# A change to a kernel

A Trainium2 kernel in Tile. Each change is traced through the code before it is run; then its result is given, and at the end why.

## The inputs

From the reference program:

~~~python
D_MODEL = 1024
BATCH = 1
SEQ = 512
DEPTH = 1
CHUNK = 64
CONV_WIDTH = D_MODEL // 2
CONV_GROUPS = 8
CONV_K = 3
ATTN_HEADS = 8
HEAD_DIM = 64
ATTN_WIDTH = ATTN_HEADS * HEAD_DIM
N_BRANCH = 2
Q_BLOCK = 128
FFN_HIDDEN = 2816
FFN_CONV_K = 3
EPS = 1e-6
IN_SPLITS = (CONV_WIDTH, CONV_WIDTH, CONV_WIDTH, ATTN_WIDTH, ATTN_WIDTH, ATTN_WIDTH, ATTN_HEADS, N_BRANCH * D_MODEL)
IN_WIDTH = sum(IN_SPLITS)
kernel_name = "hybrid_gated_conv_fox_convffn"
_drawn_inputs = setup_inputs
def setup_inputs(seed: int = 0) -> dict:
    key = jax.random.key(seed)
    ks = jax.random.split(key, 16)
    f32 = jnp.float32
    L = DEPTH
    x = jax.random.normal(ks[0], (BATCH, SEQ, D_MODEL), f32)
    norm_mix_g = 1.0 + 0.02 * jax.random.normal(ks[1], (L, D_MODEL), f32)
    w_in = jax.random.normal(ks[2], (L, D_MODEL, IN_WIDTH), f32) * D_MODEL ** -0.5
    b_f = 2.0 + 0.5 * jax.random.normal(ks[3], (L, ATTN_HEADS), f32)
    b_gate = 0.02 * jax.random.normal(ks[4], (L, N_BRANCH * D_MODEL), f32)
    conv_mix_w = jax.random.normal(ks[5], (L, CONV_K, CONV_WIDTH), f32) * CONV_K ** -0.5
    w_out_conv = jax.random.normal(ks[6], (L, CONV_WIDTH, D_MODEL), f32) * CONV_WIDTH ** -0.5
    w_out_attn = jax.random.normal(ks[7], (L, ATTN_WIDTH, D_MODEL), f32) * ATTN_WIDTH ** -0.5
    w_o = jax.random.normal(ks[8], (L, D_MODEL, D_MODEL), f32) * D_MODEL ** -0.5
    norm_ffn_g = 1.0 + 0.02 * jax.random.normal(ks[9], (L, D_MODEL), f32)
    w_up = jax.random.normal(ks[10], (L, D_MODEL, 2 * FFN_HIDDEN), f32) * D_MODEL ** -0.5
    conv_ffn_w = jax.random.normal(ks[11], (L, FFN_CONV_K, 2 * FFN_HIDDEN), f32) * FFN_CONV_K ** -0.5
    w_down = jax.random.normal(ks[12], (L, FFN_HIDDEN, D_MODEL), f32) * FFN_HIDDEN ** -0.5
    norm_f_g = 1.0 + 0.02 * jax.random.normal(ks[13], (D_MODEL,), f32)
    return {"x": x, "norm_mix_g": norm_mix_g, "w_in": w_in, "b_f": b_f, "b_gate": b_gate,
            "conv_mix_w": conv_mix_w, "w_out_conv": w_out_conv, "w_out_attn": w_out_attn,
            "w_o": w_o, "norm_ffn_g": norm_ffn_g, "w_up": w_up, "conv_ffn_w": conv_ffn_w,
            "w_down": w_down, "norm_f_g": norm_f_g}
def setup_inputs(seed=0):
    import zlib
    import numpy as np
    out = dict(_drawn_inputs(seed))
    spreads = {}
    factors = {'norm_mix_g': 2.673, 'b_gate': 8.0, 'norm_ffn_g': 11.562, 'norm_f_g': 7.506}
    for name, (base, spread) in spreads.items():
        noise = np.random.default_rng([zlib.crc32(name.encode()), seed]).standard_normal(out[name].shape)
        drawn = base * np.exp(spread * noise) if base else spread * noise
        out[name] = __import__('jax').numpy.asarray(drawn.astype(out[name].dtype))
    for name, factor in factors.items():
        out[name] = (out[name] * factor).astype(out[name].dtype)
    return out
~~~

## The kernel

This version passes the check below.

~~~python
from contextlib import ExitStack
import concourse.bass as bass
import concourse.tile as tile
from concourse import mybir
from concourse.masks import make_identity
from concourse._compat import with_exitstack
F32 = mybir.dt.float32
F32R = mybir.dt.float32r
AF = mybir.ActivationFunctionType
ALU = mybir.AluOpType
P = 128
D = 1024
S = 512
KB = D // P
NT = S // P
H = 8
HD = 64
CW = 512
FFN = 2816
NP = FFN // P
EPS = 1e-6
NWARM = 8
NPP = 4
NCT = 5
POOL_OUT = (1, 3, 5)
BIG = 1e30
G1, G2, GF, BG, CM, CF, BF = 0, 8, 16, 24, 40, 52, 184
ME, MO = 185, 186
NV = 187
VW = 4 * HD + H
WC = 2 * (S + H)
@with_exitstack
def block_kernel(ctx, tc, xT, vecs, wv, win, wmix, wo, wup, wdn, outT):
    nc = tc.nc
    PSUM = bass.MemoryType.PSUM
    cp = ctx.enter_context(tc.tile_pool(name="cp", bufs=1))
    wp = ctx.enter_context(tc.tile_pool(name="wp", bufs=2))
    ps = ctx.enter_context(tc.tile_pool(name="ps", bufs=1, space=PSUM))
    def bank(i, name):
        return ps.tile([P, S], F32, tag=f"b{i}", name=name)
    def ring(*ids):
        st = [0]
        def f(name):
            st[0] += 1
            return bank(ids[(st[0] - 1) % len(ids)], name)
        return f
    vec = cp.tile([P, NV], F32, tag="vec", name="vec")
    nc.gpsimd.dma_start(vec, vecs)
    def col(i):
        return vec[:, i : i + 1]
    ident = cp.tile([P, P], F32, tag="ident", name="ident")
    make_identity(nc, ident)
    ones = cp.tile([P, P], F32, tag="ones", name="ones")
    nc.vector.memset(ones, 1.0)
    strip = cp.tile([P, S], F32, tag="strip", name="strip")
    nc.gpsimd.memset(strip, 0.0)
    nc.gpsimd.affine_select(
        out=strip[:, 3 * P :],
        in_=strip[:, 3 * P :],
        compare_op=ALU.is_ge,
        fill=BIG,
        base=0,
        pattern=[[-1, P]],
        channel_multiplier=1,
    )
    warm = bank(7, "warm")
    for i in range(NWARM):
        nc.tensor.matmul(warm[:, :P], ones, ones, start=True, stop=True)
    def chunk(src, name, ncol=D):
        raw = wp.tile([P, WC], F32, tag="raw", name=f"raw_{name}", bufs=3)[:, :ncol]
        nc.sync.dma_start(raw, src)
        hi = wp.tile([P, WC], F32R, tag="whi", name=f"whi_{name}", bufs=2)[:, :ncol]
        lo = wp.tile([P, WC], F32R, tag="wlo", name=f"wlo_{name}", bufs=2)[:, :ncol]
        nc.scalar.activation(hi, raw, AF.Copy)
        nc.vector.tensor_sub(lo, raw, hi.bitcast(F32))
        return hi, lo
    def mm3(out, wh, wl, xh, xl, start, stop):
        nc.tensor.matmul(out, wh, xh, start=start, stop=False)
        nc.tensor.matmul(out, wl, xh, start=False, stop=False)
        nc.tensor.matmul(out, wh, xl, start=False, stop=stop)
    ex = cp.tile([P, NT], F32, tag="ex", name="ex")
    nc.gpsimd.memset(ex, -0.5)
    def rstd_of(sums, blocks, bc, bb, name):
        n = len(blocks)
        pc = bank(bc, f"pc_{name}")
        for i, sq in enumerate(sums):
            for t in range(n):
                nc.tensor.matmul(
                    pc[:, t : t + 1], sq[:, t * P : (t + 1) * P], ones[:, 0:1],
                    start=i == 0 and t == 0, stop=i == len(sums) - 1 and t == n - 1,
                )
        ms = cp.tile([P, NT], F32, tag="ms", name=f"ms_{name}", bufs=2)
        nc.vector.tensor_scalar(ms[:, :n], pc[:, :n], 1.0 / D, EPS, op0=ALU.mult, op1=ALU.add)
        rc = cp.tile([P, NT], F32, tag="rc", name=f"rc_{name}", bufs=2)
        nc.gpsimd.tensor_tensor(rc[:, :n], ms[:, :n], ex[:, :n], op=ALU.pow)
        dg = cp.tile([P, NT, P], F32, tag="dg", name=f"dg_{name}")
        for t in range(n):
            nc.vector.tensor_scalar_mul(dg[:, t, :], ident, rc[:, t : t + 1])
        pb = bank(bb, f"pb_{name}")
        nc.tensor.matmul(
            pb[:, : n * P], ones, dg.rearrange("p a b -> p (a b)")[:, : n * P], start=True, stop=True
        )
        return rc, pb
    def rstd_sb(pb, name):
        rb = cp.tile([P, S], F32, tag="rb", name=f"rb_{name}")
        nc.scalar.activation(rb, pb, AF.Copy)
        return rb
    ab = ExitStack()
    abp = ab.enter_context(tc.tile_pool(name="abp", bufs=1))
    xgh = abp.tile([P, KB, S], F32R, tag="xgh", name="xgh")
    xgl = abp.tile([P, KB, S], F32R, tag="xgl", name="xgl")
    oth = abp.tile([P, 4, S], F32R, tag="oth", name="oth")
    otl = abp.tile([P, 4, S], F32R, tag="otl", name="otl")
    ych = abp.tile([P, 4, S], F32R, tag="ych", name="ych")
    ycl = abp.tile([P, 4, S], F32R, tag="ycl", name="ycl")
    at = ExitStack()
    ap = at.enter_context(tc.tile_pool(name="ap", bufs=1, side="right"))
    def ct(name):
        return ap.tile([P, S], F32, tag="ct", name=name, bufs=NCT)
    vh = ap.tile([P, NT, 4, 3, HD], F32R, tag="vh", name="vh")
    vl = ap.tile([P, NT, 4, 3, HD], F32R, tag="vl", name="vl")
    for t in (vh, vl):
        nc.gpsimd.memset(t.bitcast(F32)[:, :, :, 1, :], 0.0)
    ssq = cp.tile([P, S], F32, tag="ssq", name="ssq1")
    pa = [bank(t, f"pa{t}") for t in range(NT)]
    pb_ = [bank(4 + t, f"pb{t}") for t in range(NT // 2)]
    pb = [pb_[t // 2][:, (t % 2) * 4 * HD : (t % 2 + 1) * 4 * HD] for t in range(NT)]
    xs2 = None
    for kb in range(KB):
        if kb % 2 == 0:
            xs2 = ap.tile([P, 2, S], F32, tag="qt" if kb < 4 else "ka", name=f"xs{kb}", bufs=2)
        xs = xs2[:, kb % 2, :]
        nc.sync.dma_start(xs, xT[:, kb, :])
        wh, wl = chunk(wv[kb], f"v{kb}", S + H)
        nc.scalar.activation(xgh[:, kb, :], xs, AF.Copy, scale=col(G1 + kb))
        nc.vector.scalar_tensor_tensor(
            xgl[:, kb, :], xs, col(G1 + kb), xgh.bitcast(F32)[:, kb, :], op0=ALU.mult, op1=ALU.subtract
        )
        if kb == 0:
            nc.scalar.activation(ssq, xs, AF.Square)
        else:
            sq = ap.tile([P, S], F32, tag="pp", name=f"sq{kb}", bufs=NPP)
            nc.scalar.activation(sq, xs, AF.Square)
            nc.gpsimd.tensor_add(ssq, ssq, sq)
        if kb == KB - 1:
            rc1, pb1 = rstd_of([ssq], range(NT), 6, 7, "n1")
            rb1 = rstd_sb(pb1, "n1")
        for t in range(NT):
            ts = slice(t * P, (t + 1) * P)
            xh, xl = xgh[:, kb, ts], xgl[:, kb, ts]
            mm3(pa[t][:, :VW], xh, xl, wh[:, :VW], wl[:, :VW], kb == 0, kb == KB - 1)
            mm3(pb[t], xh, xl, wh[:, VW:], wl[:, VW:], kb == 0 and t % 2 == 0, kb == KB - 1 and t % 2 == 1)
    fr = ap.tile([4 * H, S], F32R, tag="fr", name="fr")
    zn = ap.tile([P, NT, 4, H], F32, tag="zn", name="zn")
    for t in range(NT):
        src = pa[t][:, 4 * HD : VW].unsqueeze(1).to_broadcast([P, 4, H])
        nc.vector.tensor_scalar_mul(zn[:, t], src, rc1[:, t : t + 1])
    pz = bank(6, "pz")
    for t in range(NT):
        nc.tensor.transpose(
            pz[: 4 * H, t * P : (t + 1) * P], zn[:, t].rearrange("p a b -> p (a b)"), ident
        )
    def forget():
        n = 4 * H
        bf, me, mo = vec[:n, BF : BF + 1], vec[:n, ME : ME + 1], vec[:n, MO : MO + 1]
        z, e, o = ct("fz")[:n, :], ct("fe")[:n, :], ct("fo")[:n, :]
        nc.scalar.activation(e, pz[:n, :], AF.Abs, bias=bf)
        nc.scalar.activation(e, e, AF.Exp, scale=-1.0)
        nc.scalar.activation(e, e, AF.Ln, bias=1.0)
        nc.vector.tensor_scalar(z, pz[:n, :], bf, 0.0, op0=ALU.add, op1=ALU.min)
        nc.vector.tensor_sub(z, z, e)
        nc.gpsimd.memset(o, 1.0)
        nc.vector.tensor_tensor_scan(e, o, z, 0.0, op0=ALU.mult, op1=ALU.add)
        hi = ap.tile([n, S], F32R, tag="ct", name="fh", bufs=NCT)
        nc.scalar.activation(hi, e, AF.Copy)
        nc.vector.tensor_sub(e, e, hi.bitcast(F32))
        nc.vector.tensor_scalar_mul(e, e, mo)
        nc.vector.scalar_tensor_tensor(fr, hi.bitcast(F32), me, e, op0=ALU.mult, op1=ALU.add)
    forget()
    for t in range(NT):
        for g, (p, w) in enumerate(((pa[t], 4 * HD), (pb[t], 4 * HD))):
            src = p[:, :w].rearrange("p (a b c) -> p a b c", a=2, b=2)
            for e in range(2):
                pr = slice(2 * g, 2 * g + 2)
                nc.scalar.activation(vh[:, t, pr, 2 * e, :], src[:, :, e, :], AF.Copy, scale=rc1[:, t : t + 1])
                nc.vector.scalar_tensor_tensor(
                    vl[:, t, pr, 2 * e, :], src[:, :, e, :], rc1[:, t : t + 1],
                    vh.bitcast(F32)[:, t, pr, 2 * e, :], op0=ALU.mult, op1=ALU.subtract,
                )
    def proj(idx, name, evac, bank):
        st = {}
        def half(i):
            if i == 0:
                st["w"] = chunk(win[idx], name)
                st["p"] = bank(f"p_{name}")
            wh, wl = st["w"]
            for kb in range(4 * i, 4 * i + 4):
                ks = slice(kb * P, (kb + 1) * P)
                mm3(st["p"], wh[:, ks], wl[:, ks], xgh[:, kb, :], xgl[:, kb, :], kb == 0, kb == KB - 1)
            if i == 1:
                evac(st["p"])
        return [lambda: half(0), lambda: half(1)]
    QB = [ap.tile([P, 2, S], F32R, tag=f"qb{i}", name=f"qb{i}") for i in range(2)]
    KBt = [ap.tile([P, 2, S], F32R, tag=f"kb{i}", name=f"kb{i}") for i in range(2)]
    for t in (*QB, *KBt):
        nc.gpsimd.memset(t.bitcast(F32)[HD : HD + 4, :, :], 1.0)
    QT, KA = {}, {}
    def evac_qk(pr, isq):
        def f(p):
            nm = f"{'q' if isq else 'k'}{pr}"
            t = ct(f"t_{nm}")
            if isq:
                nc.vector.scalar_tensor_tensor(t, p, -(HD ** -0.5), rb1, op0=ALU.mult, op1=ALU.mult)
            else:
                nc.vector.tensor_mul(t, p, rb1)
            hi = ap.tile([P, S], F32R, tag="qkh", name=f"h_{nm}", bufs=1)
            lo = ap.tile([P, S], F32R, tag="qkl", name=f"l_{nm}", bufs=1)
            nc.scalar.activation(hi, t, AF.Copy)
            nc.vector.tensor_sub(lo, t, hi.bitcast(F32))
            a = ap.tile([P, 2, S], F32R, tag="qt" if isq else "ka", name=f"a_{nm}", bufs=2)
            b = (QB if isq else KBt)[pr % 2]
            (QT if isq else KA)[pr] = a
            for e in range(2):
                hs = slice(e * HD, (e + 1) * HD)
                def mv(dst, src):
                    nc.sync.dma_start(dst.bitcast(F32), src.bitcast(F32))
                mv(a[:HD, e, :], hi[hs, :])
                mv(a[HD:, e, :], (lo if isq else hi)[hs, :])
                mv(b[:HD, e, :], (hi if isq else lo)[hs, :])
                h = 2 * pr + e
                f0 = h + (2 * H if isq else 0)
                r = HD + (0 if isq else 2)
                mv(b[r : r + 2, e, :], fr[f0 : f0 + H + 1 : H, :])
        return f
    def taps(u, z, w):
        nc.scalar.activation(u, z, AF.Copy, scale=col(w + 2))
        nc.vector.scalar_tensor_tensor(
            u[:, 1:], z[:, : S - 1], col(w + 1), u[:, 1:], op0=ALU.mult, op1=ALU.add
        )
        nc.vector.scalar_tensor_tensor(
            u[:, 2:], z[:, : S - 2], col(w), u[:, 2:], op0=ALU.mult, op1=ALU.add
        )
    cst = {}
    def evac_cc(i):
        def f(p):
            cst[i] = ct(f"cc{i}")
            nc.vector.tensor_mul(cst[i], p, rb1)
        return f
    def evac_cin(i):
        def f(p):
            z, u = ct(f"z{i}"), ct(f"u{i}")
            nc.vector.tensor_mul(z, p, rb1)
            nc.gpsimd.tensor_mul(z, z, cst[i])
            taps(u, z, CM + 3 * i)
            cst[i] = u
        return f
    def evac_cb(i):
        def f(p):
            y = ct(f"y{i}")
            nc.vector.tensor_mul(y, p, rb1)
            nc.gpsimd.tensor_mul(y, y, cst[i])
            nc.scalar.activation(ych[:, i, :], y, AF.Copy)
            nc.vector.tensor_sub(ycl[:, i, :], y, ych.bitcast(F32)[:, i, :])
        return f
    PT, PA = {}, {}
    def scores(pr, e, qb):
        n = (qb + 1) * P
        nn = max(n, 256)
        qs = slice(qb * P, (qb + 1) * P)
        s = bank_s(f"s{pr}{e}{qb}")
        nc.tensor.matmul(s[:, :nn], QT[pr][:, e, qs], KA[pr][:, e, :nn], start=True, stop=False)
        nc.tensor.matmul(
            s[:, :nn], QB[pr % 2][: HD + 4, e, qs], KBt[pr % 2][: HD + 4, e, :nn], start=False, stop=True
        )
        m = ap.tile([P, 4], F32, tag="m", name=f"m{pr}{e}{qb}", bufs=6)
        nc.vector.tensor_tensor_reduce(
            s[:, :n], s[:, :n], strip[:, S - n :], 1.0, 3.0e38, ALU.add, ALU.min, m[:, 0:1]
        )
        pt = ap.tile([P, S], F32, tag="pp", name=f"pp{pr}{e}{qb}", bufs=NPP)
        nc.scalar.activation(
            pt[:, :n], s[:, :n], AF.Exp, scale=-1.0, bias=m[:, 0:1], accum_out=m[:, 1:2]
        )
        nc.vector.reciprocal(m[:, 2:3], m[:, 1:2])
        nc.gpsimd.tensor_scalar(pt[:, :n], pt[:, :n], m[:, 2:3], 0.0, op0=ALU.mult, op1=ALU.add)
        PA[pr, e, qb] = pt
    def transp(pr, e, qb):
        n = (qb + 1) * P
        half, r = qb // 2, qb % 2
        if r == 0:
            PT[pr, e, half] = [
                ap.tile([P, 2 * half + 2, 2 * P], F32R, tag=f"pt{x}{half}", name=f"pt{x}{pr}{e}{half}", bufs=2) for x in "hl"
            ]
        th, tl = PT[pr, e, half]
        pt = PA.pop((pr, e, qb))
        tp = bank_t(f"tp{pr}{e}{qb}")
        for kb in range(qb + 1):
            ks = slice(kb * P, (kb + 1) * P)
            nc.tensor.transpose(tp[:, ks], pt[:, ks], ident)
        rs = slice(r * P, (r + 1) * P)
        src = tp[:, :n].rearrange("p (a b) -> p a b", b=P)
        nc.scalar.activation(th[:, : qb + 1, rs], src, AF.Copy)
        nc.vector.tensor_sub(tl[:, : qb + 1, rs], src, th.bitcast(F32)[:, : qb + 1, rs])
    def attend(pr, half):
        o = bank(7, f"o{pr}{half}")
        nk = 2 * half + 2
        for e in range(2):
            th, tl = PT.pop((pr, e, half))
            for kb in range(nk):
                cs = slice(P, 2 * P) if kb == nk - 1 else slice(0, 2 * P)
                wh = vh[:, kb, pr, e : e + 2, :].rearrange("p a b -> p (a b)")
                wl = vl[:, kb, pr, e : e + 2, :].rearrange("p a b -> p (a b)")
                mm3(
                    o[:, cs], wh, wl, th[:, kb, cs], tl[:, kb, cs],
                    e == 0 and kb == 0, e == 1 and kb == nk - 1,
                )
        hs = slice(half * 2 * P, (half + 1) * 2 * P)
        nc.scalar.activation(oth[:, pr, hs], o[:, : 2 * P], AF.Copy)
        nc.vector.tensor_sub(otl[:, pr, hs], o[:, : 2 * P], oth.bitcast(F32)[:, pr, hs])
    def run_all(fs):
        for f in fs:
            f()
    first = ring(7, 0, 1, 2)
    run_all(proj(12, "q0", evac_qk(0, True), first))
    run_all(proj(16, "k0", evac_qk(0, False), first))
    run_all(proj(13, "q1", evac_qk(1, True), first))
    run_all(proj(17, "k1", evac_qk(1, False), first))
    acc, bank_s, bank_t = ring(0, 1, 2), ring(3, 4), ring(5, 6)
    def conv(i):
        return (
            proj(4 + i, f"cc{i}", evac_cc(i), acc)
            + proj(8 + i, f"cin{i}", evac_cin(i), acc)
            + proj(i, f"cb{i}", evac_cb(i), acc)
        )
    def qk(pr):
        return proj(12 + pr, f"q{pr}", evac_qk(pr, True), acc) + proj(16 + pr, f"k{pr}", evac_qk(pr, False), acc)
    fill = conv(0) + qk(2) + conv(1) + qk(3) + conv(2) + conv(3)
    units = [(pr, e, qb) for pr in range(4) for hf in range(2) for qb in (2 * hf, 2 * hf + 1) for e in range(2)]
    LT, LA = 3, 5
    for i in range(max(len(units) + LA, len(fill))):
        if i < len(units):
            scores(*units[i])
        if i < len(fill):
            fill[i]()
        if 0 <= i - LT < len(units):
            transp(*units[i - LT])
        if 0 <= i - LA < len(units):
            pr, e, qb = units[i - LA]
            if e == 1 and qb % 2 == 1:
                attend(pr, qb // 2)
    at.close()
    acc = ring(*range(8))
    xp = ctx.enter_context(tc.tile_pool(name="xp", bufs=1, side="right"))
    x1 = xp.tile([P, KB, S], F32, tag="x1", name="x1")
    x1h = xp.tile([P, KB, S], F32R, tag="x1h", name="x1h")
    x1l = xp.tile([P, KB, S], F32R, tag="x1l", name="x1l")
    mg = ExitStack()
    mp = mg.enter_context(tc.tile_pool(name="mp", bufs=1))
    mh = mp.tile([P, KB, S], F32R, tag="mh", name="mh")
    ml = mp.tile([P, KB, S], F32R, tag="ml", name="ml")
    def mt(name):
        return mp.tile([P, S], F32, tag="mt", name=name, bufs=6)
    def evac_gate(idx, dst):
        def f(p):
            g = mt(f"g{idx}")
            nc.vector.tensor_mul(g, p, rb1)
            nc.scalar.activation(g, g, AF.Sigmoid, bias=col(BG + idx))
            dst.append(g)
        return f
    for j in range(KB):
        gs = []
        run_all(proj(20 + j, f"ga{j}", evac_gate(j, gs), acc))
        run_all(proj(28 + j, f"gb{j}", evac_gate(8 + j, gs), acc))
        wh, wl = chunk(wmix[j], f"mix{j}")
        yc, ya = acc(f"yc{j}"), acc(f"ya{j}")
        for pp, hh, ll, o in ((yc, ych, ycl, 0), (ya, oth, otl, 4)):
            for k in range(4):
                ks = slice((o + k) * P, (o + k + 1) * P)
                mm3(pp, wh[:, ks], wl[:, ks], hh[:, k, :], ll[:, k, :], k == 0, k == 3)
        a, b = gs
        nc.vector.tensor_mul(a, a, yc)
        nc.vector.tensor_mul(b, b, ya)
        nc.gpsimd.tensor_add(a, a, b)
        nc.scalar.activation(mh[:, j, :], a, AF.Copy)
        nc.vector.tensor_sub(ml[:, j, :], a, mh.bitcast(F32)[:, j, :])
    ssq2 = cp.tile([P, S], F32, tag="ssq", name="ssq2", bufs=1)
    def square_into(ssq, x, first, pool, name):
        if first:
            nc.scalar.activation(ssq, x, AF.Square)
        else:
            sq = pool.tile([P, S], F32, tag="sq", name=name, bufs=2)
            nc.scalar.activation(sq, x, AF.Square)
            nc.gpsimd.tensor_add(ssq, ssq, sq)
    def lead(srcs, names, xh, xl):
        w = [chunk(s, n) for s, n in zip(srcs, names)]
        p = [acc(f"p_{n}") for n in names]
        for kbs in (range(KB - 1), (KB - 1,)):
            for (wh, wl), q in zip(w, p):
                for kb in kbs:
                    ks = slice(kb * P, (kb + 1) * P)
                    mm3(q, wh[:, ks], wl[:, ks], xh[:, kb, :], xl[:, kb, :], kb == 0, kb == KB - 1)
        return p
    def block(src, name, xh, xl):
        wh, wl = chunk(src, name)
        q = acc(f"p_{name}")
        for kb in range(KB):
            ks = slice(kb * P, (kb + 1) * P)
            mm3(q, wh[:, ks], wl[:, ks], xh[:, kb, :], xl[:, kb, :], kb == 0, kb == KB - 1)
        return q
    po = None
    for j in range(KB):
        if j == 0:
            po = lead([wo[0], wo[1]], ["wo0", "wo1"], mh, ml)
        p = po[j] if j < 2 else block(wo[j], f"wo{j}", mh, ml)
        xr = mt(f"xr{j}")
        nc.sync.dma_start(xr, xT[:, j, :])
        nc.vector.tensor_add(x1[:, j, :], p, xr)
        nc.scalar.activation(x1h[:, j, :], x1[:, j, :], AF.Copy, scale=col(G2 + j))
        nc.vector.scalar_tensor_tensor(
            x1l[:, j, :], x1[:, j, :], col(G2 + j), x1h.bitcast(F32)[:, j, :],
            op0=ALU.mult, op1=ALU.subtract,
        )
        square_into(ssq2, x1[:, j, :], j == 0, mp, f"sq2_{j}")
    mg.close()
    ab.close()
    fp = ctx.enter_context(tc.tile_pool(name="fp", bufs=1))
    gh = fp.tile([P, NP, S], F32R, tag="gh", name="gh")
    gl = fp.tile([P, NP, S], F32R, tag="gl", name="gl")
    rb2 = None
    for j in range(NP):
        uu = []
        if j == 0:
            pu = lead([wup[0], wup[1]], ["up00", "up01"], x1h, x1l)
            _, pb2 = rstd_of([ssq2], range(NT), 6, 7, "n2")
            rb2 = rstd_sb(pb2, "n2")
            acc = ring(0, 1, 2, 3, 4, 5, 6, 7)
        for s_ in range(2):
            p = pu[s_] if j == 0 else block(wup[2 * j + s_], f"up{j}{s_}", x1h, x1l)
            z = fp.tile([P, S], F32, tag="fz", name=f"fz{j}{s_}", bufs=3)
            nc.vector.tensor_mul(z, p, rb2)
            u = fp.tile([P, S], F32, tag="fu", name=f"fu{j}{s_}", bufs=4)
            taps(u, z, CF + 3 * (2 * j + s_))
            uu.append(u)
        a, b = uu
        nc.scalar.activation(a, a, AF.Silu)
        nc.gpsimd.tensor_mul(a, a, b)
        nc.scalar.activation(gh[:, j, :], a, AF.Copy)
        nc.vector.tensor_sub(gl[:, j, :], a, gh.bitcast(F32)[:, j, :])
    ssq3 = cp.tile([P, S], F32, tag="ssq", name="ssq3")
    def down(j, c):
        k0 = 8 * c
        nk = min(8, NP - k0)
        wh, wl = chunk(wdn[j, :, k0 * P : (k0 + nk) * P], f"dn{j}{c}", nk * P)
        def f(p, ts):
            for k in range(nk):
                ks = slice(k * P, (k + 1) * P)
                kb = k0 + k
                mm3(p, wh[:, ks], wl[:, ks], gh[:, kb, ts], gl[:, kb, ts], kb == 0, kb == NP - 1)
        return f
    full = slice(0, S)
    for j in range(KB - 1):
        p = bank(j % 4, f"pd{j}")
        for c in range(3):
            down(j, c)(p, full)
        nc.vector.tensor_add(x1[:, j, :], p, x1[:, j, :])
        square_into(ssq3, x1[:, j, :], j == 0, fp, f"sq3_{j}")
        nc.scalar.activation(x1[:, j, :], x1[:, j, :], AF.Copy, scale=col(GF + j))
    j = KB - 1
    halves = [slice(0, S // 2), slice(S // 2, S)]
    ph = [bank(3, "pdA")[:, : S // 2], bank(4, "pdB")[:, : S // 2]]
    def finish(i):
        hs = halves[i]
        x7 = x1[:, j, hs]
        nc.vector.tensor_add(x7, ph[i], x7)
        sq = fp.tile([P, S], F32, tag="sq", name=f"sq3_7{i}", bufs=2)[:, : S // 2]
        nc.scalar.activation(sq, x7, AF.Square)
        _, pb = rstd_of([ssq3[:, hs], sq], range(2), 5 + i, 0 + i, f"n3{i}")
        pb = pb[:, : S // 2]
        nc.scalar.activation(x7, x7, AF.Copy, scale=col(GF + j))
        rb = fp.tile([P, S // 2], F32, tag="rb3", name=f"rb3{i}")
        nc.scalar.activation(rb, pb, AF.Copy)
        for g in range(4):
            for m in (2 * g, 2 * g + 1):
                if m in POOL_OUT:
                    nc.gpsimd.tensor_mul(x1[:, m, hs], x1[:, m, hs], rb)
                else:
                    nc.vector.tensor_mul(x1[:, m, hs], x1[:, m, hs], pb)
            eng = nc.sync if g % 2 == 0 else nc.scalar
            eng.dma_start(outT[:, 2 * g : 2 * g + 2, hs], x1[:, 2 * g : 2 * g + 2, hs])
    d0 = down(j, 0)
    for i in range(2):
        d0(ph[i], halves[i])
    d12 = [down(j, c) for c in (1, 2)]
    for i in range(2):
        for d in d12:
            d(ph[i], halves[i])
        finish(i)
_INS = ["xT", "vecs", "wv", "win", "wmix", "wo", "wup", "wdn"]
_OUTS = [((P, KB, S), "float32")]
def _layout(i):
    import numpy as np
    i = {k: np.asarray(v) for k, v in i.items()}
    f = np.float32
    def cols(v):
        return v.reshape(-1, P).T
    def taps(w):
        return w.reshape(3, -1, P).transpose(2, 1, 0)
    def blocks(w):
        k, n = w.shape
        return w.reshape(k // P, P, n // P, P).transpose(2, 1, 0, 3).reshape(n // P, P, k)
    x = i["x"][0]
    wi = i["w_in"][0]
    vecs = np.zeros((P, NV), f)
    vecs[:, G1 : G1 + 8] = cols(i["norm_mix_g"][0])
    vecs[:, G2 : G2 + 8] = cols(i["norm_ffn_g"][0])
    vecs[:, GF : GF + 8] = cols(i["norm_f_g"])
    vecs[:, BG : BG + 16] = cols(i["b_gate"][0])
    vecs[:, CM : CM + 12] = taps(i["conv_mix_w"][0]).reshape(P, 12)
    cf = taps(i["conv_ffn_w"][0])
    cf = np.stack([cf[:, :NP], cf[:, NP:]], axis=2)
    vecs[:, CF : CF + 132] = cf.reshape(P, 132)
    for g, (me, mo) in enumerate(((1, 0), (0, 1), (-1, 0), (0, -1))):
        vecs[g * H : (g + 1) * H, BF] = i["b_f"][0]
        vecs[g * H : (g + 1) * H, ME] = me
        vecs[g * H : (g + 1) * H, MO] = mo
    wqk = wi[:, 3 * CW : 3 * CW + 2 * S]
    wvv = wi[:, 3 * CW + 2 * S : 3 * CW + 3 * S]
    o = 3 * CW + 3 * S
    wf = wi[:, o : o + H]
    win = np.concatenate([blocks(wi[:, : 3 * CW]), blocks(wqk), blocks(wi[:, o + H :])])
    wv = np.concatenate([wvv[:, : 4 * HD], wf, wvv[:, 4 * HD :]], axis=1).reshape(KB, P, S + H)
    wmix = np.concatenate([i["w_out_conv"][0], i["w_out_attn"][0]], axis=0)
    wup = blocks(i["w_up"][0])
    wup = np.stack([wup[:NP], wup[NP:]], axis=1).reshape(2 * NP, P, D)
    return {
        "xT": x.T.reshape(KB, P, S).transpose(1, 0, 2),
        "vecs": vecs,
        "wv": wv,
        "win": win,
        "wmix": blocks(wmix),
        "wo": blocks(i["w_o"][0]),
        "wup": wup,
        "wdn": blocks(i["w_down"][0]),
    }
def kernel(**inputs):
    import numpy as _np
    import concourse.bacc as _bacc
    import concourse.tile as _tile
    from concourse import mybir as _mybir
    from concourse.bass_utils import run_bass_kernel_spmd as _run
    laid = _layout(inputs)
    nc = _bacc.Bacc("TRN2", target_bir_lowering=False, num_devices=1)
    arrays, args = {}, []
    for name in _INS:
        a = _np.ascontiguousarray(laid[name])
        arrays[f"in_{name}_dram"] = a
        args.append(nc.dram_tensor(f"in_{name}_dram", a.shape, _mybir.dt.from_np(a.dtype), kind="ExternalInput").ap())
    for i, (shape, dtype) in enumerate(_OUTS):
        dt = _mybir.dt.from_np(_np.dtype(dtype))
        args.append(nc.dram_tensor(f"out_{i}_dram", shape, dt, kind="ExternalOutput").ap())
    with _tile.TileContext(nc) as tc:
        block_kernel(tc, *args)
    r = _run(nc, [arrays], core_ids=[0])
    got = r.results[0]["out_0_dram"]
    return _np.ascontiguousarray(got.transpose(1, 0, 2).reshape(D, S).T).reshape(1, S, D)
~~~

## The check

Each version is built for the chip and then run in the instruction-level simulator with its race detector on. The run must end, and the outputs must be finite and agree with the reference within bounds. A version can fail by a data race, a semaphore race, a deadlock, NaN or inf, wrong values, a read of memory that it has not written, or a refusal by the build. The simulator fills memory that was never written with NaN and refuses most reads of bytes that still belong to an earlier tile. Tile gives a tile its slot at its first write; tiles of one tag take their slots in the order in which the code first writes them, while other ready work may be reordered; a deadlock over slots is found when the kernel is built.

## Change 1, to the kernel above

~~~diff
--- before.py
+++ after.py
@@ -19,7 +19,8 @@
 FFN = 2816
 NP = FFN // P
 EPS = 1e-6
-NWARM = 8
+PIN = True
+NWARM = 10
 NPP = 4
 NCT = 5
 POOL_OUT = (1, 3, 5)
@@ -36,6 +37,8 @@
     cp = ctx.enter_context(tc.tile_pool(name="cp", bufs=1))
     wp = ctx.enter_context(tc.tile_pool(name="wp", bufs=2))
     ps = ctx.enter_context(tc.tile_pool(name="ps", bufs=1, space=PSUM))
+    def keep(ins):
+        return tc.keep_in_program_order(ins) if PIN else ins
     def bank(i, name):
         return ps.tile([P, S], F32, tag=f"b{i}", name=name)
     def ring(*ids):
@@ -63,32 +66,36 @@
         pattern=[[-1, P]],
         channel_multiplier=1,
     )
+    tbl = cp.tile([P, 1], F32, tag="tbl", name="tbl")
+    nc.scalar.activation(tbl, ones[:, :1], AF.Exp)
     warm = bank(7, "warm")
     for i in range(NWARM):
-        nc.tensor.matmul(warm[:, :P], ones, ones, start=True, stop=True)
-    def chunk(src, name, ncol=D):
+        keep(nc.tensor.matmul(warm[:, :P], ones, ones, start=True, stop=True))
+    def chunk(src, name, ncol=D, dve=False):
         raw = wp.tile([P, WC], F32, tag="raw", name=f"raw_{name}", bufs=3)[:, :ncol]
         nc.sync.dma_start(raw, src)
         hi = wp.tile([P, WC], F32R, tag="whi", name=f"whi_{name}", bufs=2)[:, :ncol]
         lo = wp.tile([P, WC], F32R, tag="wlo", name=f"wlo_{name}", bufs=2)[:, :ncol]
-        nc.scalar.activation(hi, raw, AF.Copy)
+        if dve:
+            nc.vector.tensor_copy(hi, raw)
+        else:
+            nc.scalar.activation(hi, raw, AF.Copy)
         nc.vector.tensor_sub(lo, raw, hi.bitcast(F32))
         return hi, lo
     def mm3(out, wh, wl, xh, xl, start, stop):
-        nc.tensor.matmul(out, wh, xh, start=start, stop=False)
-        nc.tensor.matmul(out, wl, xh, start=False, stop=False)
-        nc.tensor.matmul(out, wh, xl, start=False, stop=stop)
+        keep(nc.tensor.matmul(out, wh, xh, start=start, stop=False))
+        keep(nc.tensor.matmul(out, wl, xh, start=False, stop=False))
+        keep(nc.tensor.matmul(out, wh, xl, start=False, stop=stop))
     ex = cp.tile([P, NT], F32, tag="ex", name="ex")
     nc.gpsimd.memset(ex, -0.5)
-    def rstd_of(sums, blocks, bc, bb, name):
-        n = len(blocks)
+    def rstd_col(sums, n, bc, name):
         pc = bank(bc, f"pc_{name}")
         for i, sq in enumerate(sums):
             for t in range(n):
-                nc.tensor.matmul(
+                keep(nc.tensor.matmul(
                     pc[:, t : t + 1], sq[:, t * P : (t + 1) * P], ones[:, 0:1],
                     start=i == 0 and t == 0, stop=i == len(sums) - 1 and t == n - 1,
-                )
+                ))
         ms = cp.tile([P, NT], F32, tag="ms", name=f"ms_{name}", bufs=2)
         nc.vector.tensor_scalar(ms[:, :n], pc[:, :n], 1.0 / D, EPS, op0=ALU.mult, op1=ALU.add)
         rc = cp.tile([P, NT], F32, tag="rc", name=f"rc_{name}", bufs=2)
@@ -96,11 +103,13 @@
         dg = cp.tile([P, NT, P], F32, tag="dg", name=f"dg_{name}")
         for t in range(n):
             nc.vector.tensor_scalar_mul(dg[:, t, :], ident, rc[:, t : t + 1])
+        return rc, dg
+    def rstd_bc(dg, n, bb, name):
         pb = bank(bb, f"pb_{name}")
-        nc.tensor.matmul(
+        keep(nc.tensor.matmul(
             pb[:, : n * P], ones, dg.rearrange("p a b -> p (a b)")[:, : n * P], start=True, stop=True
-        )
-        return rc, pb
+        ))
+        return pb
     def rstd_sb(pb, name):
         rb = cp.tile([P, S], F32, tag="rb", name=f"rb_{name}")
         nc.scalar.activation(rb, pb, AF.Copy)
@@ -131,7 +140,7 @@
             xs2 = ap.tile([P, 2, S], F32, tag="qt" if kb < 4 else "ka", name=f"xs{kb}", bufs=2)
         xs = xs2[:, kb % 2, :]
         nc.sync.dma_start(xs, xT[:, kb, :])
-        wh, wl = chunk(wv[kb], f"v{kb}", S + H)
+        wh, wl = chunk(wv[kb], f"v{kb}", S + H, kb == 0)
         nc.scalar.activation(xgh[:, kb, :], xs, AF.Copy, scale=col(G1 + kb))
         nc.vector.scalar_tensor_tensor(
             xgl[:, kb, :], xs, col(G1 + kb), xgh.bitcast(F32)[:, kb, :], op0=ALU.mult, op1=ALU.subtract
@@ -142,51 +151,13 @@
             sq = ap.tile([P, S], F32, tag="pp", name=f"sq{kb}", bufs=NPP)
             nc.scalar.activation(sq, xs, AF.Square)
             nc.gpsimd.tensor_add(ssq, ssq, sq)
-        if kb == KB - 1:
-            rc1, pb1 = rstd_of([ssq], range(NT), 6, 7, "n1")
-            rb1 = rstd_sb(pb1, "n1")
         for t in range(NT):
             ts = slice(t * P, (t + 1) * P)
             xh, xl = xgh[:, kb, ts], xgl[:, kb, ts]
             mm3(pa[t][:, :VW], xh, xl, wh[:, :VW], wl[:, :VW], kb == 0, kb == KB - 1)
             mm3(pb[t], xh, xl, wh[:, VW:], wl[:, VW:], kb == 0 and t % 2 == 0, kb == KB - 1 and t % 2 == 1)
-    fr = ap.tile([4 * H, S], F32R, tag="fr", name="fr")
-    zn = ap.tile([P, NT, 4, H], F32, tag="zn", name="zn")
-    for t in range(NT):
-        src = pa[t][:, 4 * HD : VW].unsqueeze(1).to_broadcast([P, 4, H])
-        nc.vector.tensor_scalar_mul(zn[:, t], src, rc1[:, t : t + 1])
-    pz = bank(6, "pz")
-    for t in range(NT):
-        nc.tensor.transpose(
-            pz[: 4 * H, t * P : (t + 1) * P], zn[:, t].rearrange("p a b -> p (a b)"), ident
-        )
-    def forget():
-        n = 4 * H
-        bf, me, mo = vec[:n, BF : BF + 1], vec[:n, ME : ME + 1], vec[:n, MO : MO + 1]
-        z, e, o = ct("fz")[:n, :], ct("fe")[:n, :], ct("fo")[:n, :]
-        nc.scalar.activation(e, pz[:n, :], AF.Abs, bias=bf)
-        nc.scalar.activation(e, e, AF.Exp, scale=-1.0)
-        nc.scalar.activation(e, e, AF.Ln, bias=1.0)
-        nc.vector.tensor_scalar(z, pz[:n, :], bf, 0.0, op0=ALU.add, op1=ALU.min)
-        nc.vector.tensor_sub(z, z, e)
-        nc.gpsimd.memset(o, 1.0)
-        nc.vector.tensor_tensor_scan(e, o, z, 0.0, op0=ALU.mult, op1=ALU.add)
-        hi = ap.tile([n, S], F32R, tag="ct", name="fh", bufs=NCT)
-        nc.scalar.activation(hi, e, AF.Copy)
-        nc.vector.tensor_sub(e, e, hi.bitcast(F32))
-        nc.vector.tensor_scalar_mul(e, e, mo)
-        nc.vector.scalar_tensor_tensor(fr, hi.bitcast(F32), me, e, op0=ALU.mult, op1=ALU.add)
-    forget()
-    for t in range(NT):
-        for g, (p, w) in enumerate(((pa[t], 4 * HD), (pb[t], 4 * HD))):
-            src = p[:, :w].rearrange("p (a b c) -> p a b c", a=2, b=2)
-            for e in range(2):
-                pr = slice(2 * g, 2 * g + 2)
-                nc.scalar.activation(vh[:, t, pr, 2 * e, :], src[:, :, e, :], AF.Copy, scale=rc1[:, t : t + 1])
-                nc.vector.scalar_tensor_tensor(
-                    vl[:, t, pr, 2 * e, :], src[:, :, e, :], rc1[:, t : t + 1],
-                    vh.bitcast(F32)[:, t, pr, 2 * e, :], op0=ALU.mult, op1=ALU.subtract,
-                )
+            if (kb, t) == (KB - 1, 0):
+                rc1, dg1 = rstd_col([ssq], NT, 6, "n1")
     def proj(idx, name, evac, bank):
         st = {}
         def half(i):
@@ -205,7 +176,11 @@
     for t in (*QB, *KBt):
         nc.gpsimd.memset(t.bitcast(F32)[HD : HD + 4, :, :], 1.0)
     QT, KA = {}, {}
-    def evac_qk(pr, isq):
+    def mv(dst, src):
+        nc.sync.dma_start(dst.bitcast(F32), src.bitcast(F32))
+    def put_f(dst, f0):
+        mv(dst, fr[f0 : f0 + H + 1 : H, :])
+    def evac_qk(pr, isq, late=None):
         def f(p):
             nm = f"{'q' if isq else 'k'}{pr}"
             t = ct(f"t_{nm}")
@@ -222,15 +197,17 @@
             (QT if isq else KA)[pr] = a
             for e in range(2):
                 hs = slice(e * HD, (e + 1) * HD)
-                def mv(dst, src):
-                    nc.sync.dma_start(dst.bitcast(F32), src.bitcast(F32))
                 mv(a[:HD, e, :], hi[hs, :])
                 mv(a[HD:, e, :], (lo if isq else hi)[hs, :])
                 mv(b[:HD, e, :], (hi if isq else lo)[hs, :])
                 h = 2 * pr + e
                 f0 = h + (2 * H if isq else 0)
                 r = HD + (0 if isq else 2)
-                mv(b[r : r + 2, e, :], fr[f0 : f0 + H + 1 : H, :])
+                aux = (b[r : r + 2, e, :], f0)
+                if late is None:
+                    put_f(*aux)
+                else:
+                    late.append(aux)
         return f
     def taps(u, z, w):
         nc.scalar.activation(u, z, AF.Copy, scale=col(w + 2))
@@ -268,10 +245,10 @@
         nn = max(n, 256)
         qs = slice(qb * P, (qb + 1) * P)
         s = bank_s(f"s{pr}{e}{qb}")
-        nc.tensor.matmul(s[:, :nn], QT[pr][:, e, qs], KA[pr][:, e, :nn], start=True, stop=False)
-        nc.tensor.matmul(
+        keep(nc.tensor.matmul(s[:, :nn], QT[pr][:, e, qs], KA[pr][:, e, :nn], start=True, stop=False))
+        keep(nc.tensor.matmul(
             s[:, :nn], QB[pr % 2][: HD + 4, e, qs], KBt[pr % 2][: HD + 4, e, :nn], start=False, stop=True
-        )
+        ))
         m = ap.tile([P, 4], F32, tag="m", name=f"m{pr}{e}{qb}", bufs=6)
         nc.vector.tensor_tensor_reduce(
             s[:, :n], s[:, :n], strip[:, S - n :], 1.0, 3.0e38, ALU.add, ALU.min, m[:, 0:1]
@@ -295,7 +272,7 @@
         tp = bank_t(f"tp{pr}{e}{qb}")
         for kb in range(qb + 1):
             ks = slice(kb * P, (kb + 1) * P)
-            nc.tensor.transpose(tp[:, ks], pt[:, ks], ident)
+            keep(nc.tensor.transpose(tp[:, ks], pt[:, ks], ident))
         rs = slice(r * P, (r + 1) * P)
         src = tp[:, :n].rearrange("p (a b) -> p a b", b=P)
         nc.scalar.activation(th[:, : qb + 1, rs], src, AF.Copy)
@@ -319,11 +296,53 @@
     def run_all(fs):
         for f in fs:
             f()
-    first = ring(7, 0, 1, 2)
-    run_all(proj(12, "q0", evac_qk(0, True), first))
-    run_all(proj(16, "k0", evac_qk(0, False), first))
-    run_all(proj(13, "q1", evac_qk(1, True), first))
-    run_all(proj(17, "k1", evac_qk(1, False), first))
+    fr = ap.tile([4 * H, S], F32R, tag="fr", name="fr")
+    zn = ap.tile([P, NT, 4, H], F32, tag="zn", name="zn")
+    for t in range(NT):
+        src = pa[t][:, 4 * HD : VW].unsqueeze(1).to_broadcast([P, 4, H])
+        nc.vector.tensor_scalar_mul(zn[:, t], src, rc1[:, t : t + 1])
+    def forget():
+        n = 4 * H
+        bf, me, mo = vec[:n, BF : BF + 1], vec[:n, ME : ME + 1], vec[:n, MO : MO + 1]
+        z, e, o = ct("fz")[:n, :], ct("fe")[:n, :], ct("fo")[:n, :]
+        nc.scalar.activation(e, pz[:n, :], AF.Abs, bias=bf)
+        nc.scalar.activation(e, e, AF.Exp, scale=-1.0)
+        nc.scalar.activation(e, e, AF.Ln, bias=1.0)
+        nc.vector.tensor_scalar(z, pz[:n, :], bf, 0.0, op0=ALU.add, op1=ALU.min)
+        nc.vector.tensor_sub(z, z, e)
+        nc.gpsimd.memset(o, 1.0)
+        nc.vector.tensor_tensor_scan(e, o, z, 0.0, op0=ALU.mult, op1=ALU.add)
+        hi = ap.tile([n, S], F32R, tag="ct", name="fh", bufs=NCT)
+        nc.scalar.activation(hi, e, AF.Copy)
+        nc.vector.tensor_sub(e, e, hi.bitcast(F32))
+        nc.vector.tensor_scalar_mul(e, e, mo)
+        nc.vector.scalar_tensor_tensor(fr, hi.bitcast(F32), me, e, op0=ALU.mult, op1=ALU.add)
+    for t in range(NT):
+        for g, (p, w) in enumerate(((pa[t], 4 * HD), (pb[t], 4 * HD))):
+            src = p[:, :w].rearrange("p (a b c) -> p a b c", a=2, b=2)
+            for e in range(2):
+                pr = slice(2 * g, 2 * g + 2)
+                nc.scalar.activation(vh[:, t, pr, 2 * e, :], src[:, :, e, :], AF.Copy, scale=rc1[:, t : t + 1])
+                nc.vector.scalar_tensor_tensor(
+                    vl[:, t, pr, 2 * e, :], src[:, :, e, :], rc1[:, t : t + 1],
+                    vh.bitcast(F32)[:, t, pr, 2 * e, :], op0=ALU.mult, op1=ALU.subtract,
+                )
+    aux0 = []
+    f0, f1 = proj(12, "q0", evac_qk(0, True, aux0), ring(7))
+    f0()
+    rb1 = rstd_sb(rstd_bc(dg1, NT, 6, "n1"), "n1")
+    f1()
+    run_all(proj(16, "k0", evac_qk(0, False, aux0), ring(6)))
+    pz = bank(7, "pz")
+    for t in range(NT):
+        keep(nc.tensor.transpose(
+            pz[: 4 * H, t * P : (t + 1) * P], zn[:, t].rearrange("p a b -> p (a b)"), ident
+        ))
+    forget()
+    for a in aux0:
+        put_f(*a)
+    run_all(proj(13, "q1", evac_qk(1, True), ring(0)))
+    run_all(proj(17, "k1", evac_qk(1, False), ring(1)))
     acc, bank_s, bank_t = ring(0, 1, 2), ring(3, 4), ring(5, 6)
     def conv(i):
         return (
@@ -390,14 +409,21 @@
             sq = pool.tile([P, S], F32, tag="sq", name=name, bufs=2)
             nc.scalar.activation(sq, x, AF.Square)
             nc.gpsimd.tensor_add(ssq, ssq, sq)
-    def lead(srcs, names, xh, xl):
+    def lead(srcs, names, xh, xl, mid=None, late=None):
         w = [chunk(s, n) for s, n in zip(srcs, names)]
         p = [acc(f"p_{n}") for n in names]
-        for kbs in (range(KB - 1), (KB - 1,)):
-            for (wh, wl), q in zip(w, p):
-                for kb in kbs:
-                    ks = slice(kb * P, (kb + 1) * P)
-                    mm3(q, wh[:, ks], wl[:, ks], xh[:, kb, :], xl[:, kb, :], kb == 0, kb == KB - 1)
+        def part(i, kbs):
+            for kb in kbs:
+                ks = slice(kb * P, (kb + 1) * P)
+                mm3(p[i], w[i][0][:, ks], w[i][1][:, ks], xh[:, kb, :], xl[:, kb, :], kb == 0, kb == KB - 1)
+        part(0, range(KB - 1))
+        if mid is not None:
+            mid()
+        part(1, range(4))
+        part(0, (KB - 1,))
+        part(1, range(4, KB))
+        if late is not None:
+            late()
         return p
     def block(src, name, xh, xl):
         wh, wl = chunk(src, name)
@@ -429,10 +455,13 @@
     for j in range(NP):
         uu = []
         if j == 0:
-            pu = lead([wup[0], wup[1]], ["up00", "up01"], x1h, x1l)
-            _, pb2 = rstd_of([ssq2], range(NT), 6, 7, "n2")
-            rb2 = rstd_sb(pb2, "n2")
-            acc = ring(0, 1, 2, 3, 4, 5, 6, 7)
+            nrm = {}
+            def mid():
+                nrm["c"] = rstd_col([ssq2], NT, 6, "n2")
+            def late():
+                nrm["b"] = rstd_sb(rstd_bc(nrm["c"][1], NT, 7, "n2"), "n2")
+            pu = lead([wup[0], wup[1]], ["up00", "up01"], x1h, x1l, mid, late)
+            rb2 = nrm["b"]
         for s_ in range(2):
             p = pu[s_] if j == 0 else block(wup[2 * j + s_], f"up{j}{s_}", x1h, x1l)
             z = fp.tile([P, S], F32, tag="fz", name=f"fz{j}{s_}", bufs=3)
@@ -473,8 +502,8 @@
         nc.vector.tensor_add(x7, ph[i], x7)
         sq = fp.tile([P, S], F32, tag="sq", name=f"sq3_7{i}", bufs=2)[:, : S // 2]
         nc.scalar.activation(sq, x7, AF.Square)
-        _, pb = rstd_of([ssq3[:, hs], sq], range(2), 5 + i, 0 + i, f"n3{i}")
-        pb = pb[:, : S // 2]
+        _, dg = rstd_col([ssq3[:, hs], sq], 2, 5 + i, f"n3{i}")
+        pb = rstd_bc(dg, 2, 0 + i, f"n3{i}")[:, : S // 2]
         nc.scalar.activation(x7, x7, AF.Copy, scale=col(GF + j))
         rb = fp.tile([P, S // 2], F32, tag="rb3", name=f"rb3{i}")
         nc.scalar.activation(rb, pb, AF.Copy)
~~~

### Trace

1. The diff, in order.
   - Constants: `PIN = True`, `NWARM` 8 to 10.
   - `keep` wraps PE instructions in `tc.keep_in_program_order`.
   - New `cp` tile `tbl` [128,1], written by an Exp of `ones[:, :1]`.
   - `chunk` gains `dve`; with it, `hi` is written by `nc.vector.tensor_copy`.
   - `rstd_of` splits into `rstd_col` (bank `bc`, tags `ms`, `rc`, `dg`) and `rstd_bc` (bank `bb`).
   - The n1 column sum moves to after the mm3s of (kb=7, t=0), bank 6. The n1 broadcast moves to bank 6, between the two halves of q0.
   - `fr`, `zn`, `forget` and the vh/vl evacuation move down. `pz` goes from bank 6 to 7. q0, k0, q1, k1 use banks 7, 6, 0, 1.
   - `evac_qk` can defer the `fr` copies through `late`; `mv` is hoisted, `put_f` added.
   - `lead` is reordered, with `mid` and `late` callbacks. The second `acc = ring(0,...,7)` is gone.
   - `finish` calls the two new functions.

2. `tbl` reads `ones`, which `nc.vector.memset(ones, 1.0)` writes earlier in the code; exp(1) is finite and nothing reads `tbl`. Is there room? Bytes per partition while `ap` is open:
   - cp: 768+512+512+2048+32+64+64+2048+2048+2048, plus the new 32, is 10176.
   - wp: seven tiles of 1040×4 = 4160 give 29120.
   - abp: 2×16384 + 4×8192 = 65536.
   - ap: ct 10240, vh/vl 24576, qt/ka 16384, pp 8192, fr 2048, zn 512, QB/KB 16384, qkh/qkl 4096, m 192, pt 24576, in all 107200.

   The total is 212032. The Trainium skill's SBUF page leaves about 208 KiB, or about 212,800 bytes, once the DMA scratch is taken. That leaves about 800 bytes, and growth is 32. It fits.

3. `chunk(wv[kb], f"v{kb}", S + H, kb == 0)`: the fourth positional argument is `dve`, so only v0 uses VectorE. The copy is SBUF to SBUF, F32 to F32R, and the same engine already writes F32R into `lo`. Could the split change value? `lo = raw - hi.bitcast(F32)` takes whatever `hi` holds, so hi+lo recovers raw either way.

4. Names. Is `fr` bound before `put_f` reads it? The only early callers are q0 and k0, which append to `aux0`; `put_f(*a)` runs after `forget()`, and `fr` is assigned above that. Is `rb1` bound before an evacuation? `f0()` runs half 0 with no evac, `rb1 = rstd_sb(...)` follows, then `f1()` evacuates. `rc1, dg1` are bound at (7,0), before `zn`. The parameters `late` and `f0` shadow outer names only locally. `pb` at kernel level stays the list, since `rstd_bc` has its own.

5. Could the pinned PE order close a cycle? Each PE instruction must need only work printed earlier. The n1 sum needs `ssq`, completed by the Pool add of sq7, printed before the t loop. It writes bank 6, new there. PE then does t=1..3 of kb=7, which need only xgh/xgl and v7.
   - Bank 7: warm, p_q0, pz. p_q0 needs warm's matmuls only; pz needs q0's evacuation, which needs rb1.
   - rb1 comes from pb_n1 in bank 6, whose predecessor pc_n1 is released by the `ms` read. pb_n1 needs `dg1`, DVE work printed earlier.
   - p_k0 in bank 6 needs pb_n1 read by `rstd_sb`, printed earlier.
   - p_q1 in bank 0 and p_k1 in bank 1 need pa0 and pa1 released; the zn and vh/vl readers are printed before q0.

   No backward edge appears in this span.

6. Slots in the same span. `ct` has 5 slots, first written t_q0, t_k0, fe, fz, fo, fh, t_q1, t_k1. fh takes the slot of t_q0, freed by q0's `lo` subtraction. t_q1 and t_k1 wait on k0's subtraction and on forget's ends, all earlier. `qkh`/`qkl` have one slot: h_k0 waits for q0's copies to `a` and `b`; the deferred copies read `fr` only, so they hold no `qkh`. `qt` goes xs0, xs2, a_q0, a_q1; `ka` likewise.

7. Do the deferred copies reach the right rows? For q0, r=64, f0 = 16+h; for k0, r=66, f0 = h. Rows 64..67 were set to 1.0 by the memset, and two rows are overwritten in each of QB[0], KBt[0]. The first scores(0,0,0) comes after these in the code and reads `[: HD + 4]`, so Tile orders it. Nothing else touches these rows before q2's and k2's evacuations at fill 7 and 9, after unit 7's scores at i=7.

8. Attention under pinning.
   - `pp` has 4 slots: scores(4) takes what transp(0) freed at i=3.
   - Middle trip i=8: attend(0,0) after unit 3 pops tiles written by transp up to i=6; pth0 of pr 1 is first written at i=11.
   - Last trip: i=36 attends unit 31, transposed at i=34.
   - Banks 3/4, 5/6, 7 and 0..2 are disjoint; the second tp needs bank 6 from p_k0, already evacuated.

   All edges run forward here too.

9. `lead`: bank 0 takes kb 0..6, then 7; bank 1 takes kb 0..3, then 4..7. Each group has one start at kb 0 and one stop at kb 7, in separate banks. For wup, `mid` writes pc_n2 in bank 6 while banks 0 and 1 are open. A `first_mm` clears bits only in its own bank, by the Trainium skill's PSUM page, so neither sum is harmed. pc_n2 has its start at t=0 only, the other columns overwriting clear bits.

10. Removed ring reset: merge uses 8×4 = 32 banks, wo 8, so up00 and up01 get 0 and 1. The next block gets 2, then 3, 4, 5, 6, 7. Bank 6 waits on pc_n2's read and bank 7 on the rb2 copy; both are printed earlier. wo6 and wo7 held 6 and 7 and are evacuated before. `ssq2` is complete with wo7's evacuation, which needs no later PE work. `dg` has one slot: dg_n1's last reader is far back, and `rb_n2` follows rb1's last gate.

11. `finish`: n=2 writes `dg[:, 0:2]`, and `rstd_bc` reads `: 2 * P`, so unwritten columns are not read. dg_n31 waits for the n30 broadcast. Banks 5/0 and 6/1 avoid pdA in 3 and pdB in 4. dn72 takes dn70's slot after both `d0` calls.

12. `tc.keep_in_program_order` itself is not printed; the Trainium skill does not say what it does. The use is a wrapper whose result is dropped. Taken by its name, it fixes an order that steps 5 to 11 find feasible.

13. Weighing: no fault was met. The riskiest new access is the deferred write of `fr` rows into QB[0]/KBt[0], closed by `for a in aux0: put_f(*a)` after `forget()` and before any scores. What remains is the unseen ordering call and the margin of about 800 bytes. The forecast is a pass.

Verdict before the run: it passes the check (chance of passing: 86 in 100).

### Result

The version passed the check.

## Why change 1 passed

A near version read memory that it had not written, or went out of bounds:

~~~text
RuntimeError: Attempt to read data for sbuf tensor fr_428 (id: 63) accessed memory that's uninitialized
~~~

From that version to this one:

~~~diff
--- before.py
+++ after.py
@@ -177,5 +177,9 @@
         nc.gpsimd.memset(t.bitcast(F32)[HD : HD + 4, :, :], 1.0)
     QT, KA = {}, {}
-    def evac_qk(pr, isq):
+    def mv(dst, src):
+        nc.sync.dma_start(dst.bitcast(F32), src.bitcast(F32))
+    def put_f(dst, f0):
+        mv(dst, fr[f0 : f0 + H + 1 : H, :])
+    def evac_qk(pr, isq, late=None):
         def f(p):
             nm = f"{'q' if isq else 'k'}{pr}"
@@ -194,6 +198,4 @@
             for e in range(2):
                 hs = slice(e * HD, (e + 1) * HD)
-                def mv(dst, src):
-                    nc.sync.dma_start(dst.bitcast(F32), src.bitcast(F32))
                 mv(a[:HD, e, :], hi[hs, :])
                 mv(a[HD:, e, :], (lo if isq else hi)[hs, :])
@@ -202,5 +204,9 @@
                 f0 = h + (2 * H if isq else 0)
                 r = HD + (0 if isq else 2)
-                mv(b[r : r + 2, e, :], fr[f0 : f0 + H + 1 : H, :])
+                aux = (b[r : r + 2, e, :], f0)
+                if late is None:
+                    put_f(*aux)
+                else:
+                    late.append(aux)
         return f
     def taps(u, z, w):
@@ -322,9 +328,10 @@
                     vh.bitcast(F32)[:, t, pr, 2 * e, :], op0=ALU.mult, op1=ALU.subtract,
                 )
-    f0, f1 = proj(12, "q0", evac_qk(0, True), ring(7))
+    aux0 = []
+    f0, f1 = proj(12, "q0", evac_qk(0, True, aux0), ring(7))
     f0()
     rb1 = rstd_sb(rstd_bc(dg1, NT, 6, "n1"), "n1")
     f1()
-    run_all(proj(16, "k0", evac_qk(0, False), ring(6)))
+    run_all(proj(16, "k0", evac_qk(0, False, aux0), ring(6)))
     pz = bank(7, "pz")
     for t in range(NT):
@@ -333,4 +340,6 @@
         ))
     forget()
+    for a in aux0:
+        put_f(*a)
     run_all(proj(13, "q1", evac_qk(1, True), ring(0)))
     run_all(proj(17, "k1", evac_qk(1, False), ring(1)))
~~~

The place most likely to break was the read of `fr`. Its rows are written only by the last line of `forget()`, and the change moves `forget()` behind the evacuations of q0 and k0, which used to copy `fr[f0 : f0 + H + 1 : H, :]` themselves.

The near version has the moved `forget()` but keeps `mv(b[r : r + 2, e, :], fr[f0 : f0 + H + 1 : H, :])` inside `evac_qk`. So `f1()` issues a read of `fr` ahead of its first write, and the message says the read of `fr_428` found memory that is uninitialized. It names no instruction; the copy in q0's evacuation is the likely first reader.

This version passes `aux0` to `evac_qk` for q0 and k0, appends the destinations, and runs `for a in aux0:` with `put_f(*a)` after `forget()`. q1 and k1 come later and copy at once. In the kernel before the change, `forget()` stood ahead of all four projections.

The deciding rule comes from the message and the code: dependencies follow the order of the code, so a read printed before the only write has no producer to wait for.

On a chip. No chip run of this version is shown, and a pass in the simulator leaves that open.

The trace in hindsight. One clause is false, without effect on the verdict: step 9 says that `mid` writes pc_n2 while banks 0 and 1 are open, but `mid()` runs before `part(1, range(4))`, so only bank 0's group is open then. Step 4 decided it: it asks whether `fr` is bound before `put_f` reads it and closes that with the order `forget()`, then the `aux0` loop, which also puts the write before the read. Step 7 adds the rows, 64 and 66, and the first reader, scores(0,0,0). The space sum recounts to 212032 bytes, about 800 under the limit of about 212,800. Step 12 rested on the unprinted `tc.keep_in_program_order`; the pass settles, for the build and the simulator only, that the pinned order has no slot deadlock and that the space suffices.

To carry over. When a producer is moved later past code that reads its result through a closure, list each call of that closure and check that every read is issued after the producer's write, or is deferred until then.
